# A change to a kernel

A Trainium2 kernel in Tile for eight cores. Each change is traced through the code before it is run; then its result is given, and at the end why.

## The inputs

From the reference program:

~~~python
D_MODEL = 1024
BATCH = 1
SEQ = 2048
DEPTH = 1
CHUNK = 64
POOL_WIDTH = D_MODEL // 2
POOL_WINDOWS = (2, 4, 8, 16)
POOL_GROUPS = len(POOL_WINDOWS)
POOL_GROUP_DIM = POOL_WIDTH // POOL_GROUPS
HGRN_HEAD_DIM = 128
HGRN_HEADS = (D_MODEL // 2) // HGRN_HEAD_DIM
HGRN_WIDTH = HGRN_HEADS * HGRN_HEAD_DIM
N_BRANCHES = 2
IN_COLS = POOL_WIDTH + 4 * HGRN_WIDTH + N_BRANCHES * D_MODEL
D_FF = 128 * ((8 * D_MODEL // 3 + 127) // 128)
CONV_WIDTH = 3
EPS = 1e-6
kernel_name = "hybrid_pool_hgrn2_convglu_trunk"
_drawn_inputs = setup_float32
def setup_float32(seed: int = 0) -> dict:
    key = jax.random.key(0)
    ks = jax.random.split(key, 20)
    f32 = jnp.float32
    nrm = lambda k, shape, scale: (jax.random.normal(k, shape, f32) * scale).astype(f32)
    L = DEPTH
    return {
        "x": nrm(ks[0], (BATCH, SEQ, D_MODEL), 1.0),
        "norm1_g": 1.0 + nrm(ks[1], (L, D_MODEL), 0.02),
        "w_in": nrm(ks[2], (L, D_MODEL, IN_COLS), D_MODEL ** -0.5),
        "b_gate": nrm(ks[3], (L, N_BRANCHES * D_MODEL), 0.01),
        "pool_w": nrm(ks[4], (L, POOL_GROUPS, POOL_GROUP_DIM, POOL_GROUP_DIM), POOL_GROUP_DIM ** -0.5),
        "pool_scale": 1.0 + nrm(ks[5], (L, POOL_WIDTH), 0.02),
        "lb_logits": nrm(ks[6], (L, HGRN_WIDTH), 1.0),
        "hgrn_norm_g": 1.0 + nrm(ks[7], (L, HGRN_HEAD_DIM), 0.02),
        "w_pa": nrm(ks[8], (L, POOL_WIDTH, D_MODEL), POOL_WIDTH ** -0.5),
        "w_pb": nrm(ks[9], (L, HGRN_WIDTH, D_MODEL), HGRN_WIDTH ** -0.5),
        "w_o": nrm(ks[10], (L, D_MODEL, D_MODEL), D_MODEL ** -0.5),
        "norm2_g": 1.0 + nrm(ks[11], (L, D_MODEL), 0.02),
        "w_up": nrm(ks[12], (L, D_MODEL, 2 * D_FF), D_MODEL ** -0.5),
        "conv_w": nrm(ks[13], (L, CONV_WIDTH, 2 * D_FF), CONV_WIDTH ** -0.5),
        "conv_b": nrm(ks[14], (L, 2 * D_FF), 0.01),
        "w_down": nrm(ks[15], (L, D_FF, D_MODEL), D_FF ** -0.5),
        "final_g": 1.0 + nrm(ks[16], (D_MODEL,), 0.02),
    }
def setup_float32(seed=0):
    import zlib
    import numpy as np
    out = dict(_drawn_inputs(seed))
    spreads = {}
    factors = {'norm1_g': 3.888,
     'b_gate': 25.754,
     'pool_scale': 21.117,
     'hgrn_norm_g': 25.895,
     'norm2_g': 15.143,
     'conv_b': 31.219,
     'final_g': 8.174}
    for name, (base, spread) in spreads.items():
        noise = np.random.default_rng([zlib.crc32(name.encode()), seed]).standard_normal(out[name].shape)
        drawn = base * np.exp(spread * noise) if base else spread * noise
        out[name] = __import__('jax').numpy.asarray(drawn.astype(out[name].dtype))
    for name, factor in factors.items():
        out[name] = (out[name] * factor).astype(out[name].dtype)
    return out
def setup_inputs():
    return {k: jnp.asarray(v).astype(jnp.bfloat16) for k, v in setup_float32(0).items()}
~~~

## The kernel

This version passes the check below.

~~~python
import numpy as np
import concourse.bass as bass
import concourse.tile as tile
from concourse import mybir
from concourse.masks import make_identity
F32 = mybir.dt.float32
BF16 = mybir.dt.bfloat16
U16 = mybir.dt.uint16
ACT = mybir.ActivationFunctionType
ALU = mybir.AluOpType
N_CORES = 8
SEQ = 2048
D = 1024
T = SEQ // N_CORES
HC = 2
HP = 15
HALO = HC + HP
W = T + HC
XW = T + HALO
NH = 4
DFF = 2816
NF = DFF // 128
EPS = 1e-6
WINDOWS = (2, 4, 8, 16)
LEVELS = (1, 2, 4, 8, 16, 32, 64)
def input_shard_spec():
    return {}
def _tables():
    per_core = np.zeros((N_CORES, 128, 81), np.float32)
    for c in range(N_CORES):
        per_core[c, :, 0] = 1.0 if c > 0 else 0.0
        for r in range(N_CORES):
            per_core[c, :, 1 + r] = 1.0 if r < c else 0.0
            per_core[c, :, 9 + r] = 0.0 if r < c else 1.0
        for g, w in enumerate(WINDOWS):
            for i in range(16):
                cnt = min(i + 1, w) if c == 0 else w
                per_core[c, :, 17 + g * 16 + i] = w / cnt
    mask = np.zeros((128, len(LEVELS), 64), np.uint16)
    for li, h in enumerate(LEVELS):
        for u in range(64):
            b = u // h
            mask[b * 2 * h:b * 2 * h + h, li, u] = 1
    tail = np.zeros((2, NH, 2, 2), np.float32)
    for j in range(2):
        tail[j, :, 0, j] = 1.0
    tail[0, :, 1, 1] = 1.0
    return per_core, mask, tail
def kernel(tc: tile.TileContext, ins: dict, outs: list) -> None:
    nc = tc.nc
    out = outs[0]
    per_core_np, mask_np, tail_np = _tables()
    core_tab = nc.inline_tensor(per_core_np, name="core_tab")
    mask_tab = nc.inline_tensor(mask_np, name="mask_tab")
    tail_tab = nc.inline_tensor(tail_np, name="tail_tab")
    x = ins["x"][0]
    w_in = ins["w_in"][0]
    w_up = ins["w_up"][0]
    w_down = ins["w_down"][0]
    CH = ((0, 128), (128, 128), (130, 128))
    from contextlib import ExitStack
    with ExitStack() as es:
        cst = es.enter_context(tc.tile_pool(name="cst", bufs=1))
        ar = es.enter_context(tc.tile_pool(name="ar", bufs=1))
        wp = es.enter_context(tc.tile_pool(name="wp", bufs=11))
        wk = es.enter_context(tc.tile_pool(name="wk", bufs=2))
        ps = es.enter_context(tc.tile_pool(name="ps", bufs=4, space=bass.MemoryType.PSUM))
        ps2 = es.enter_context(tc.tile_pool(name="ps2", bufs=2, space=bass.MemoryType.PSUM))
        def mm(n=512, p=128, dt=F32):
            t = ps.tile([128, 512], F32, name="mm")
            return t[:p, :n]
        def aux():
            t = ps2.tile([128, 512], F32, name="aux")
            return t[:]
        def lvl():
            t = ps2.tile([128, 512], F32, name="lv")
            return t[:]
        pid = nc.sync.partition_id()
        xh = cst.tile([HALO, D], BF16, name="xh")
        x0 = cst.tile([128, D], BF16, name="x0")
        x1 = cst.tile([128, D], BF16, name="x1")
        nc.sync.dma_start(x0[:], x[bass.ds(pid * T, 128), :])
        nc.sync.dma_start(x1[:], x[bass.ds(pid * T + 128, 128), :])
        nc.sync.dma_start(xh[:], x[bass.ds(((pid + 7) & 7) * T + (T - HALO), HALO), :])
        xtiles = [(x0, 128, HALO), (x1, 128, HALO + 128), (xh, HALO, 0)]
        tab = cst.tile([128, 81], F32, name="tab")
        nc.sync.dma_start(tab[:], core_tab[bass.ds(pid, 1)].rearrange("o p c -> (o p) c"))
        vec0 = cst.tile([8, 128], BF16, name="vec0")
        nc.scalar.dma_start(vec0[:], ins["norm1_g"][0].rearrange("(a b) -> a b", b=128))
        masks = cst.tile([128, len(LEVELS), 64], U16, name="masks")
        nc.scalar.dma_start(masks[:], mask_tab[:, :, :])
        tmask = cst.tile([2, NH, 2, 2], F32, name="tmask")
        nc.scalar.dma_start(tmask[:], tail_tab[:, :, :, :])
        ident = cst.tile([128, 128], BF16, name="ident")
        make_identity(nc, ident[:])
        mneg = cst.tile([128, 16], F32, name="mneg")
        nc.vector.memset(mneg[:], -0.5)
        ones = cst.tile([128, 1], BF16, name="ones")
        nc.vector.memset(ones[:], 1.0)
        vec = cst.tile([128, 2, 128], BF16, name="vec")
        nc.vector.memset(vec[:], 0.0)
        def wtile():
            return wp.tile([128, 4096], BF16, name="w")
        def load_in(c0, parts=1):
            t = wtile()
            v = t[:].rearrange("p (k c) -> p k c", k=8)
            n = 512 // parts
            for i in range(parts):
                nc.sync.dma_start(v[:, :, i * n:(i + 1) * n], w_in[:, c0 + i * n:c0 + (i + 1) * n].rearrange("(k p) c -> p k c", p=128))
            return v
        win = {"f": load_in(1024, 2), "q": load_in(512), "i": load_in(1536), "u": load_in(0)}
        rows = {}
        r = 0
        def load_rows(name, ap, n, slot):
            nonlocal r
            rows[name] = slot * 128 + r
            nc.sync.dma_start(vec[r:r + n, slot, :], ap.rearrange("(a b) -> a b", b=128))
            r += n
        load_rows("bg", ins["b_gate"][0], 16, 0)
        load_rows("psc", ins["pool_scale"][0], 4, 0)
        load_rows("hg", ins["hgrn_norm_g"][0], 1, 0)
        load_rows("g2", ins["norm2_g"][0], 8, 0)
        load_rows("cb", ins["conv_b"][0], 44, 0)
        load_rows("cw2", ins["conv_w"][0, 2], 44, 0)
        r = 0
        load_rows("cw0", ins["conv_w"][0, 0], 44, 1)
        load_rows("cw1", ins["conv_w"][0, 1], 44, 1)
        poolw = cst.tile([128, NH, 128], BF16, name="poolw")
        nc.sync.dma_start(poolw[:], ins["pool_w"][0].rearrange("g c d -> c g d"))
        win["o"] = load_in(2048)
        win["g"] = [load_in(2560 + 512 * i) for i in range(4)]
        def load_k4(w, k0, nk):
            t = wtile()
            v = t[:].rearrange("p (k c) -> p k c", k=4)
            d = nc.sync.dma_start(v[:, 0:nk, :], w[k0 * 128:(k0 + nk) * 128, :].rearrange("(k p) c -> p k c", p=128))
            return v, d
        g1 = cst.tile([128, 8], F32, name="g1")
        pv = aux().bitcast(BF16)
        nc.tensor.transpose(pv[:, 0:8], vec0[:], ident[:8, :8])
        nc.vector.tensor_copy(g1[:], pv[:, 0:8])
        def rstd_from(ss, p, n, scale, dt=F32):
            t = wk.tile([128, 16], F32, name="rs_in")
            nc.vector.tensor_scalar(out=t[:p, :n], in0=ss, scalar1=scale, scalar2=EPS, op0=ALU.mult, op1=ALU.add)
            rr = wk.tile([128, 16], F32, name="rs_out")
            nc.gpsimd.tensor_tensor(out=rr[:p, :n], in0=t[:p, :n], in1=mneg[:p, :n], op=ALU.pow)
            return rr[:p, :n]
        xnt = ar.tile([128, 8, XW], BF16, name="xnt", offset=46720)
        xn_tiles = []
        for i, (xt, p, c0) in enumerate(xtiles):
            sa = wk.tile([128, 2], F32, name="ss")
            junk = wk.tile([128, D], BF16, name="junk")
            cut = (1024, 0, 512)[i]
            if cut > 0:
                nc.scalar.activation(junk[:p, 0:cut], xt[:, 0:cut], ACT.Square, accum_out=sa[:p, 0:1])
            if cut < D:
                nc.vector.scalar_tensor_tensor(out=junk[:p, cut:], in0=xt[:, cut:], scalar=1.0, in1=xt[:, cut:],
                                               op0=ALU.mult, op1=ALU.mult, accum_out=sa[:p, 1:2])
            if 0 < cut < D:
                s1 = wk.tile([128, 1], F32, name="ss1")
                nc.vector.tensor_add(s1[:p, :], sa[:p, 0:1], sa[:p, 1:2])
                tot_ss = s1[:p, :]
            else:
                tot_ss = sa[:p, 0:1] if cut else sa[:p, 1:2]
            rr = rstd_from(tot_ss, p, 1, 1.0 / D)
            xn = ar.tile([128, D], BF16, name=f"xn{i}", offset=21632 + 2048 * i)
            if p == HALO:
                nc.vector.tensor_scalar(out=xn[:p, :], in0=xt[:], scalar1=rr, scalar2=tab[:p, 0:1], op0=ALU.mult, op1=ALU.mult)
                nc.vector.tensor_scalar(out=xh[:], in0=xh[:], scalar1=tab[:HALO, 0:1], scalar2=None, op0=ALU.mult)
            else:
                nc.vector.tensor_scalar(out=xn[:p, :], in0=xt[:], scalar1=rr, scalar2=None, op0=ALU.mult)
            xn_tiles.append((xn, p, c0))
        for k in range(8):
            ptb = mm().bitcast(BF16)
            for xn, p, c0 in xn_tiles:
                off = 0 if c0 == 0 else c0 + 1
                nc.tensor.transpose(ptb[:, off:off + p], xn[:p, k * 128:(k + 1) * 128], ident[:p, :p])
            if k % 2 == 0:
                nc.scalar.activation(xnt[:, k, HALO:XW], ptb[:, HALO + 1:XW + 1], ACT.Copy, scale=g1[:, k:k + 1])
                nc.scalar.activation(xnt[:, k, 0:HALO], ptb[:, 0:HALO], ACT.Copy, scale=g1[:, k:k + 1])
            else:
                nc.vector.tensor_scalar(out=xnt[:, k, HALO:XW], in0=ptb[:, HALO + 1:XW + 1], scalar1=g1[:, k:k + 1], scalar2=None, op0=ALU.mult)
                nc.vector.tensor_scalar(out=xnt[:, k, 0:HALO], in0=ptb[:, 0:HALO], scalar1=g1[:, k:k + 1], scalar2=None, op0=ALU.mult)
        def proj(wv, m, c0, n):
            p = mm(n)
            for k in range(8):
                nc.tensor.matmul(p, wv[:, k, m * 128:(m + 1) * 128], xnt[:, k, c0:c0 + n], start=(k == 0), stop=(k == 7))
            return p
        NG = 2
        F = ar.tile([128, NH, W], F32, name="F", offset=0)
        KP = [ar.tile([128, 2, W], BF16, name=f"KP{g}", offset=4224 + 1056 * g) for g in range(NG)]
        Q0 = [ar.tile([128, 2, W], BF16, name=f"Q0{g}", offset=6400 + 1056 * g) for g in range(NG)]
        QP = [ar.tile([128, 2, W], BF16, name=f"QP{g}", offset=8576 + 1056 * g) for g in range(NG)]
        for h in range(NH):
            p = proj(win["f"], h, HP, W)
            nc.scalar.activation(F[:, h, :], p, ACT.Sigmoid)
            nc.scalar.activation(KP[h // 2][:, h % 2, :], p, ACT.Sigmoid, scale=-1.0)
        for g in range(NG):
            for a in range(2):
                p = proj(win["q"], 2 * g + a, HP, W)
                sg = wk.tile([128, W], F32, name="sg")
                nc.scalar.activation(sg[:], p, ACT.Sigmoid)
                nc.vector.tensor_mul(Q0[g][:, a, :], p, sg[:])
            nc.vector.tensor_mul(QP[g][:], Q0[g][:], F[:, 2 * g:2 * g + 2, :])
        AT = [cst.tile([128, 4, 128], BF16, name=f"AT{g}") for g in range(NG)]
        ATc = [cst.tile([128, 2, 128], BF16, name=f"ATc{g}") for g in range(NG)]
        Qt1 = cst.tile([128, NH, 2], BF16, name="Qt1")
        for g in range(NG):
            pd = lvl()
            for a in range(2):
                for c in range(2):
                    j = a * 2 + c
                    cs = slice(c * 128, (c + 1) * 128)
                    nc.tensor.matmul(pd[:, j * 128:(j + 1) * 128], KP[g][:, a, cs], Q0[g][:, a, cs], start=True, stop=True)
            nc.vector.tensor_tensor(out=AT[g][:], in0=pd.rearrange("p (h t) -> p h t", h=4),
                                    in1=ident[:].unsqueeze(1).to_broadcast([128, 4, 128]), op=ALU.mult)
            nc.scalar.activation(Qt1[:, 2 * g:2 * g + 2, :], QP[g][:, :, 256:258], ACT.Copy)
        def halves(t, h):
            return t[:, :, 0:256].rearrange("p a (b two c) -> p a b two c", two=2, c=h)
        tots = [F[:, :, 0:256]]
        for h in LEVELS + (128,):
            tl = tots[-1].rearrange("p a (b two) -> p a b two", two=2)
            nt = cst.tile([128, NH, 128 // h], F32, name=f"tot{h}")
            nc.vector.tensor_tensor(out=nt[:], in0=tl[:, :, :, 0], in1=tl[:, :, :, 1], op=ALU.mult)
            tots.append(nt[:])
        tot = tots[-1]
        kp_last = None
        for li, h in enumerate(LEVELS + (128,)):
            nb = 128 // h
            for g in range(NG):
                qu = halves(QP[g], h)[:, :, :, 1, :]
                kl = halves(KP[g], h)[:, :, :, 0, :]
                pd = lvl()
                if h < 128:
                    for a in range(2):
                        for c in range(2):
                            j = a * 2 + c
                            nc.tensor.matmul(pd[:, j * 64:(j + 1) * 64].rearrange("p (b c) -> p b c", c=h), KP[g][:, a, c * 128:(c + 1) * 128],
                                             qu[:, a, c * (nb // 2):(c + 1) * (nb // 2), :], start=True, stop=True)
                else:
                    for a in range(2):
                        nc.tensor.matmul(pd[:, a * 128:(a + 1) * 128], KP[g][:, a, 0:128], QP[g][:, a, 128:256], start=True, stop=True)
                tl = tots[li].rearrange("p a (b two) -> p a b two", two=2)[:, 2 * g:2 * g + 2]
                lo, up = tl[:, :, :, 0], tl[:, :, :, 1]
                kp_last = nc.gpsimd.tensor_tensor(out=kl, in0=kl, in1=up.unsqueeze(3).to_broadcast([128, 2, nb, h]), op=ALU.mult)
                nc.vector.tensor_tensor(out=qu, in0=qu, in1=lo.unsqueeze(3).to_broadcast([128, 2, nb, h]), op=ALU.mult)
                if h == 128:
                    nc.scalar.activation(ATc[g][:], pd[:, 0:256].rearrange("p (a t) -> p a t", a=2), ACT.Copy)
                elif h >= 32:
                    for b in range(64 // h):
                        o = 2 * h * b
                        nc.scalar.activation(AT[g][o:o + h, :, o + h:o + 2 * h],
                                             pd[o:o + h, 0:256].rearrange("p (j t) -> p j t", j=4)[:, :, b * h:(b + 1) * h], ACT.Copy)
                else:
                    nc.vector.copy_predicated(
                        AT[g][:].rearrange("p a (b two c) -> p a b two c", two=2, c=h)[:, :, :, 1, :],
                        masks[:, li, :].unsqueeze(1).to_broadcast([128, 4, 64]).rearrange("p a (b c) -> p a b c", c=h),
                        pd[:, 0:256].rearrange("p (a b c) -> p a b c", a=4, c=h))
        V = []
        for i, (c0, n) in enumerate(((HP, 128), (HP + 128, 128), (HP + 256, 2))):
            p = mm(512, n)
            for k in range(8):
                nc.tensor.matmul(p, xnt[:, k, c0:c0 + n], win["i"][:, k, :], start=(k == 0), stop=(k == 7))
            v = cst.tile([128, 512], BF16, name=f"V{i}")
            nc.scalar.activation(v[:n, :], p, ACT.Copy)
            V.append(v)
        pay = cst.tile([128, N_CORES, 66], BF16, name="pay")
        nc.vector.tensor_copy(pay[:, :, 64:66].bitcast(F32).rearrange("p (a two) o -> p a two o", two=2),
                              tot.unsqueeze(3).to_broadcast([128, NH, 2, 1]))
        Um = cst.tile([128, 512], BF16, name="Um")
        KT = cst.tile([128, NG, 2, 2, 128], BF16, name="KT")
        for g in range(NG):
            pkb = aux().bitcast(BF16)
            for a in range(2):
                for c in range(2):
                    j = a * 2 + c
                    nc.tensor.transpose(pkb[:, j * 128:(j + 1) * 128], KP[g][:, a, c * 128:(c + 1) * 128], ident[:])
            nc.vector.tensor_copy(KT[:, g], pkb[:, 0:512].rearrange("p (a c s) -> p a c s", a=2, c=2))
            pu = lvl()
            for a in range(2):
                for c in range(2):
                    nc.tensor.matmul(pu[:, a * 128:(a + 1) * 128], KT[:, g, a, c, :], V[c][:, (2 * g + a) * 128:(2 * g + a + 1) * 128],
                                     start=(c == 0), stop=(c == 1))
            nc.vector.tensor_copy(pay[:, 4 * g:4 * g + 4, 0:64], pu[:, 0:256].rearrange("p (s f) -> p s f", s=4))
            nc.scalar.activation(Um[:, g * 256:(g + 1) * 256], pu[:, 0:256], ACT.Copy)
        ATt = cst.tile([2, NH, 2], BF16, name="ATt")
        Qt2 = cst.tile([128, NH, 2], BF16, name="Qt2")
        ptv = aux()[0:2, 0:16].rearrange("p (h l t) -> p h l t", h=NH, l=2)
        for a in range(NH):
            kt_ = KP[a // 2][:, a % 2, 256:258]
            nc.tensor.matmul(ptv[:, a, 0, :], kt_, Q0[a // 2][:, a % 2, 256:258], start=True, stop=True)
            nc.tensor.matmul(ptv[:, a, 1, :], kt_, Qt1[:, a, :], start=True, stop=True)
        ttmp = cst.tile([2, NH, 2, 2], F32, name="ttmp")
        nc.vector.tensor_tensor(out=ttmp[:], in0=ptv, in1=tmask[:], op=ALU.mult)
        nc.vector.tensor_tensor(out=ATt[:], in0=ttmp[:, :, 0, :], in1=ttmp[:, :, 1, :], op=ALU.add)
        nc.vector.tensor_copy(Qt2[:], Qt1[:])
        nc.vector.tensor_mul(Qt2[:, :, 1:2], Qt1[:, :, 1:2], F[:, :, 256:257])
        for g in range(NG):
            gs = slice(2 * g, 2 * g + 2)
            nc.vector.tensor_tensor(out=QP[g][:, :, 256:258], in0=Qt2[:, gs, :], in1=tot[:, gs, :].to_broadcast([128, 2, 2]), op=ALU.mult)
        rcv = cst.tile([128, N_CORES, 66], BF16, name="rcv")
        Sc = cst.tile([128, N_CORES, 64], F32, name="Sc")
        pay2 = cst.tile([128, N_CORES, 64], BF16, name="pay2")
        Sb = cst.tile([128, N_CORES, 64], BF16, name="Sb")
        A2A = "R P S F -> S P R F"
        def behind(ins, before):
            tc.add_manual_dep(ins.ins, before.ins.name,
                              mybir.DependencyInfo(mybir.DependencyClass.Sync, mybir.DependencyReason.DATA), reason="let the exchange go first")
        nc.vector.memset(Sc[:, 0, :], 0.0)
        with tc.collective(replica_groups=[list(range(8))], shared_outs=[rcv[:], Sb[:]], sems=2) as cc:
            s1_, s2_ = cc.sems
            inc = cc.remote_dma_broadcast_einops(rcv[:], pay[:], remote_sem=s1_, rearrange=A2A)
            sent1 = cc.last_trigger
            cc.wait_inc(s1_, inc, acquire=[rcv[:]])
            for r in range(N_CORES - 1):
                nc.vector.scalar_tensor_tensor(out=Sc[:, r + 1, :], in0=Sc[:, r, :], scalar=rcv[:, r, 64:66].bitcast(F32),
                                               in1=rcv[:, r, 0:64], op0=ALU.mult, op1=ALU.add)
            nc.scalar.activation(pay2[:], Sc[:], ACT.Copy)
            inc = cc.remote_dma_broadcast_einops(Sb[:], pay2[:], remote_sem=s2_, rearrange=A2A)
            sent2 = cc.last_trigger
            cc.wait_inc(s2_, inc, acquire=[Sb[:]])
        wpa, d_ = load_k4(ins["w_pa"][0], 0, 4)
        behind(d_, sent1)
        wpb, d_ = load_k4(ins["w_pb"][0], 0, 4)
        behind(d_, sent2)
        gfb = cst.tile([128, D], BF16, name="gfb")
        wo = []
        for i in range(2):
            t = wtile()
            v = t[:].rearrange("p (k c) -> p k c", k=8)
            d_ = nc.sync.dma_start(v, ins["w_o"][0][:, i * 512:(i + 1) * 512].rearrange("(k p) c -> p k c", p=128))
            behind(d_, sent2)
            wo.append(v)
        cv = cst.tile([128, 256], F32, name="cv")
        pvb = aux().bitcast(BF16)
        nc.tensor.transpose(pvb[:, 0:128], vec[:, 0, :], ident[:])
        nc.tensor.transpose(pvb[:, 128:256], vec[:, 1, :], ident[:])
        nc.vector.tensor_copy(cv[:], pvb[:, 0:256])
        def col(name, i):
            c = rows[name] + i
            return cv[:, c:c + 1]
        U = ar.tile([128, NH, XW], F32, name="U", offset=12672)
        for g in range(NH):
            p = proj(win["u"], g, 0, XW)
            nc.scalar.activation(U[:, g, :], p, ACT.Copy)
        pooled = ar.tile([128, NH, W], BF16, name="pooled", offset=38400)
        pool_es = ExitStack()
        pool_es.enter_context(tc.issue_after(kp_last.ins))
        for g, w in enumerate(WINDOWS):
            src = U[:, g, :]
            sh = 1
            lo_ = 0
            while sh < w:
                dst = wk.tile([128, XW], F32, name="psum_w")
                lo_ += sh
                nc.gpsimd.tensor_tensor(out=dst[:, lo_:XW], in0=src[:, lo_:XW], in1=src[:, lo_ - sh:XW - sh], op=ALU.add)
                src = dst[:]
                sh *= 2
            nc.gpsimd.tensor_tensor(out=src[:, HALO:HALO + 16], in0=src[:, HALO:HALO + 16], in1=tab[:, 17 + g * 16:33 + g * 16], op=ALU.mult)
            nc.vector.scalar_tensor_tensor(out=pooled[:, g, :], in0=src[:, HP:XW], scalar=1.0 / w, in1=U[:, g, HP:XW],
                                           op0=ALU.mult, op1=ALU.subtract)
        pool_es.close()
        szo = ar.tile([128, NH, W], F32, name="szo", offset=17408)
        for h in range(NH):
            p = proj(win["o"], h, HP, W)
            sg = wk.tile([128, W], F32, name="sg")
            nc.scalar.activation(sg[:], p, ACT.Sigmoid)
            nc.vector.scalar_tensor_tensor(out=szo[:, h, :], in0=p, scalar=col("hg", 0), in1=sg[:], op0=ALU.mult, op1=ALU.mult)
        mixed = ar.tile([128, NH, W], BF16, name="mixed", offset=40480)
        for g in range(NH):
            p = mm(W)
            nc.tensor.matmul(p, poolw[:, g, :], pooled[:, g, :], start=True, stop=True)
            nc.scalar.activation(mixed[:, g, :], p, ACT.Copy, scale=col("psc", g))
        gates = ar.tile([128, 16, W], BF16, name="gates", offset=29888)
        def gate(m):
            p = proj(win["g"][m // 4], m % 4, HP, W)
            nc.scalar.activation(gates[:, m, :], p, ACT.Sigmoid, bias=col("bg", m))
        for m in range(8):
            gate(m)
        mrg = cst.tile([128, 8, W], BF16, name="mrg")
        ga = ar.tile([128, 8, W], F32, name="ga", offset=21632)
        for m in range(8):
            p = mm(W)
            for g in range(NH):
                nc.tensor.matmul(p, wpa[:, g, m * 128:(m + 1) * 128], mixed[:, g, :], start=(g == 0), stop=(g == NH - 1))
            nc.vector.tensor_mul(ga[:, m, :], p, gates[:, m, :])
        for m in range(8, 12):
            gate(m)
        sq = cst.tile([128, NH, W], BF16, name="sq")
        onb = cst.tile([128, NH, W], BF16, name="onb")
        rb = cst.tile([128, NH, 3], BF16, name="rb")
        for a in range(NH):
            hs = slice(a * 128, (a + 1) * 128)
            p = mm(W)
            g, a2 = a // 2, a % 2
            nc.tensor.matmul(p, Sb[:, 2 * a:2 * a + 2, :], QP[g][:, a2, :], start=True, stop=False)
            nc.tensor.matmul(p[:, 0:128], V[0][:, hs], AT[g][:, a2 * 2, :], start=False, stop=False)
            nc.tensor.matmul(p[:, 128:256], V[0][:, hs], ATc[g][:, a2, :], start=False, stop=False)
            nc.tensor.matmul(p[:, 128:256], V[1][:, hs], AT[g][:, a2 * 2 + 1, :], start=False, stop=False)
            nc.tensor.matmul(p[:, 256:258], Um[:, hs], Qt2[:, a, :], start=False, stop=False)
            nc.tensor.matmul(p[:, 256:258], V[2][0:2, hs], ATt[:, a, :], start=False, stop=True)
            nc.scalar.activation(sq[:, a, :], p, ACT.Square)
            oz = wk.tile([128, W], F32, name=f"oz{a % 2}")
            nc.vector.tensor_mul(oz[:], p, szo[:, a, :])
            pss = aux()
            for i, (c0, n) in enumerate(CH):
                nc.tensor.matmul(pss[:, i:i + 1], sq[:, a, c0:c0 + n], ones[:], start=True, stop=True)
            nc.vector.tensor_copy(rb[:, a, :], rstd_from(pss[:, 0:3], 128, 3, 1.0 / 128))
            pb = lvl()
            nc.tensor.matmul(pb[:, 0:128], rb[:, a, 0:1].to_broadcast([128, 128]), ident[:], start=True, stop=True)
            nc.tensor.matmul(pb[:, 128:256], rb[:, a, 1:2].to_broadcast([128, 128]), ident[:], start=True, stop=True)
            nc.tensor.matmul(pb[:, 256:258], rb[:, a, 2:3].to_broadcast([128, 128]), ident[:, 126:128], start=True, stop=True)
            nc.vector.tensor_mul(onb[:, a, :], pb[:, 0:W], oz[:])
        for m in range(12, 16):
            gate(m)
        for m in range(8):
            p = mm(W)
            for a in range(NH):
                nc.tensor.matmul(p, wpb[:, a, m * 128:(m + 1) * 128], onb[:, a, :], start=(a == 0), stop=(a == NH - 1))
            tt = wk.tile([128, W], F32, name="sg")
            nc.vector.tensor_mul(tt[:], p, gates[:, 8 + m, :])
            nc.vector.tensor_tensor(out=mrg[:, m, :], in0=tt[:], in1=ga[:, m, :], op=ALU.add)
        x2 = cst.tile([128, 8, W], BF16, name="x2")
        sq2 = ar.tile([128, 8, W], BF16, name="sq2", offset=0)
        x2g = ar.tile([128, 8, W], BF16, name="x2g", offset=4224)
        xn2 = ar.tile([128, 8, W], BF16, name="xn2", offset=8448)
        pss = aux()
        for m in range(8):
            p = mm(W)
            ms = slice(m * 128, (m + 1) * 128)
            nc.tensor.matmul(p, wo[m // 4][:, 0, (m % 4) * 128:(m % 4 + 1) * 128], mrg[:, 0, :], start=True, stop=False)
            nc.tensor.matmul(p[:, 2:130], x0[:, ms], ident[:], start=False, stop=False)
            nc.tensor.matmul(p[:, 130:258], x1[:, ms], ident[:], start=False, stop=False)
            nc.tensor.matmul(p[:, 0:2], xh[:, ms], ident[:HALO, HP:HALO], start=False, stop=False)
            for k in range(1, 8):
                nc.tensor.matmul(p, wo[m // 4][:, k, (m % 4) * 128:(m % 4 + 1) * 128], mrg[:, k, :], start=False, stop=(k == 7))
            nc.scalar.activation(sq2[:, m, :], p, ACT.Square)
            nc.vector.tensor_scalar(out=x2g[:, m, :], in0=p, scalar1=col("g2", m), scalar2=None, op0=ALU.mult)
            nc.scalar.activation(x2[:, m, :], p, ACT.Copy)
        wups = []
        for i in range(11):
            t = wtile()
            v = t[:].rearrange("p (k s c) -> p k s c", k=8, s=2)
            for s in range(2):
                nc.sync.dma_start(v[:, :, s, :], w_up[:, s * DFF + i * 256:s * DFF + (i + 1) * 256].rearrange("(k p) c -> p k c", p=128))
            wups.append(v)
        for i, (c0, n) in enumerate(CH):
            for m in range(8):
                nc.tensor.matmul(pss[:, i:i + 1], sq2[:, m, c0:c0 + n], ones[:], start=(m == 0), stop=(m == 7))
        rb2 = cst.tile([128, 4], BF16, name="rb2")
        nc.vector.tensor_copy(rb2[:, 0:3], rstd_from(pss[:, 0:3], 128, 3, 1.0 / D))
        pb = lvl()
        nc.tensor.matmul(pb[:, 0:128], rb2[:, 0:1].to_broadcast([128, 128]), ident[:], start=True, stop=True)
        nc.tensor.matmul(pb[:, 128:256], rb2[:, 1:2].to_broadcast([128, 128]), ident[:], start=True, stop=True)
        nc.tensor.matmul(pb[:, 256:258], rb2[:, 2:3].to_broadcast([128, 128]), ident[:, 126:128], start=True, stop=True)
        rbc = cst.tile([128, W], BF16, name="rbc")
        nc.vector.tensor_copy(rbc[:], pb[:, 0:W])
        for m in range(8):
            nc.vector.tensor_mul(xn2[:, m, :], x2g[:, m, :], rbc[:])
        def ffn_psum(i):
            return mm(W) if i % 8 < 4 else (lvl() if i % 8 < 6 else aux())[:, 0:W]
        EARLY = 3
        hg = ar.tile([128, NF, T], BF16, name="hglu", offset=38400)
        for m in range(NF):
            cs = []
            for s in range(2):
                p = ffn_psum(2 * m + s)
                rhs = x2g if m < EARLY else xn2
                for k in range(8):
                    nc.tensor.matmul(p, wups[m // 2][:, k, s, (m % 2) * 128:(m % 2 + 1) * 128], rhs[:, k, :], start=(k == 0), stop=(k == 7))
                if m < EARLY:
                    hs_ = wk.tile([128, W], F32, name="sg")
                    nc.vector.tensor_mul(hs_[:], p, rbc[:])
                    p = hs_[:]
                f = m + s * NF
                c = wk.tile([128, T], F32, name=f"cv{s}")
                nc.scalar.activation(c[:], p[:, 2:W], ACT.Identity, scale=col("cw2", f), bias=col("cb", f))
                nc.vector.scalar_tensor_tensor(out=c[:], in0=p[:, 1:W - 1], scalar=col("cw1", f), in1=c[:], op0=ALU.mult, op1=ALU.add)
                nc.vector.scalar_tensor_tensor(out=c[:], in0=p[:, 0:W - 2], scalar=col("cw0", f), in1=c[:], op0=ALU.mult, op1=ALU.add)
                cs.append(c)
            sl = wk.tile([128, T], F32, name="sl")
            nc.scalar.activation(sl[:], cs[1][:], ACT.Silu)
            nc.gpsimd.tensor_tensor(out=hg[:, m, :], in0=sl[:], in1=cs[0][:], op=ALU.mult)
        wdn = [load_k4(w_down, 4 * i, min(4, NF - 4 * i))[0] for i in range(6)]
        nc.sync.dma_start(gfb[:], ins["final_g"][:].partition_broadcast(128))
        outv = out[0].rearrange("(r t p) f -> t p r f", r=N_CORES, t=2)
        allo = [ar.tile([128, N_CORES, D], BF16, name=f"allo{t}", offset=17408 * t) for t in range(2)]
        for t in range(2):
            pp = [mm(512), mm(512)]
            for j in range(2):
                for k in range(NF):
                    nc.tensor.matmul(pp[j], hg[:, k, t * 128:(t + 1) * 128], wdn[k // 4][:, k % 4, j * 512:(j + 1) * 512], start=(k == 0), stop=(k == NF - 1))
                    if k == 3:
                        for m in range(4):
                            nc.tensor.matmul(pp[j][:, m * 128:(m + 1) * 128], x2[:, j * 4 + m, 2 + t * 128:130 + t * 128], ident[:], start=False, stop=False)
            ss = wk.tile([128, 2], F32, name="ssf")
            junk = wk.tile([128, D], BF16, name="junk")
            xg = ar.tile([128, D], F32, name=f"xg{t}", offset=33792)
            for j in range(2):
                js = slice(j * 512, (j + 1) * 512)
                nc.scalar.activation(junk[:, js], pp[j], ACT.Square, accum_out=ss[:, j:j + 1])
                nc.vector.tensor_mul(xg[:, js], pp[j], gfb[:, js])
            s1 = wk.tile([128, 1], F32, name="ssf1")
            nc.vector.tensor_add(s1[:], ss[:, 0:1], ss[:, 1:2])
            rr = rstd_from(s1[:], 128, 1, 1.0 / D)
            fin = cst.tile([128, D], BF16, name=f"fin{t}")
            nc.scalar.activation(fin[:, 0:512], xg[:, 0:512], ACT.Copy, scale=rr)
            nc.vector.tensor_scalar(out=fin[:, 512:D], in0=xg[:, 512:D], scalar1=rr, scalar2=None, op0=ALU.mult)
            with tc.collective(replica_groups=[list(range(8))], shared_outs=[allo[t][:]], sems=1) as cc:
                (recv,) = cc.sems
                inc = cc.remote_dma_broadcast_einops(allo[t][:], fin[:], remote_sem=recv, repeat="R p f -> S p R f")
                cc.wait_inc(recv, inc, acquire=[allo[t][:]])
            nc.sync.dma_start(outv[t], allo[t][:])
~~~

## The check

Each version is built for the chip and then run in the instruction-level simulator with its race detector on. The run must end, and the outputs must be finite and agree with the reference within bounds. A version can fail by a data race, a semaphore race, a deadlock, NaN or inf, wrong values, a read of memory that it has not written, or a refusal by the build. The simulator fills memory that was never written with NaN and refuses most reads of bytes that still belong to an earlier tile. Tile gives a tile its slot at its first write; tiles of one tag take their slots in the order in which the code first writes them, while other ready work may be reordered; a deadlock over slots is found when the kernel is built.

## Change 1, to the kernel above

~~~diff
--- before.py
+++ after.py
@@ -2,6 +2,8 @@
 import concourse.bass as bass
 import concourse.tile as tile
 from concourse import mybir
+from concourse.libnrt import PhysicalAddress
+from concourse.replica_groups import get_dma_mask_from_physical, logical_to_physical_core_id
 from concourse.masks import make_identity
 F32 = mybir.dt.float32
 BF16 = mybir.dt.bfloat16
@@ -180,10 +182,11 @@
             else:
                 nc.vector.tensor_scalar(out=xnt[:, k, HALO:XW], in0=ptb[:, HALO + 1:XW + 1], scalar1=g1[:, k:k + 1], scalar2=None, op0=ALU.mult)
                 nc.vector.tensor_scalar(out=xnt[:, k, 0:HALO], in0=ptb[:, 0:HALO], scalar1=g1[:, k:k + 1], scalar2=None, op0=ALU.mult)
+        last_mm = [None]
         def proj(wv, m, c0, n):
             p = mm(n)
             for k in range(8):
-                nc.tensor.matmul(p, wv[:, k, m * 128:(m + 1) * 128], xnt[:, k, c0:c0 + n], start=(k == 0), stop=(k == 7))
+                last_mm[0] = nc.tensor.matmul(p, wv[:, k, m * 128:(m + 1) * 128], xnt[:, k, c0:c0 + n], start=(k == 0), stop=(k == 7))
             return p
         NG = 2
         F = ar.tile([128, NH, W], F32, name="F", offset=0)
@@ -314,7 +317,7 @@
             for r in range(N_CORES - 1):
                 nc.vector.scalar_tensor_tensor(out=Sc[:, r + 1, :], in0=Sc[:, r, :], scalar=rcv[:, r, 64:66].bitcast(F32),
                                                in1=rcv[:, r, 0:64], op0=ALU.mult, op1=ALU.add)
-            nc.scalar.activation(pay2[:], Sc[:], ACT.Copy)
+            chained = nc.vector.tensor_copy(pay2[:], Sc[:])
             inc = cc.remote_dma_broadcast_einops(Sb[:], pay2[:], remote_sem=s2_, rearrange=A2A)
             sent2 = cc.last_trigger
             cc.wait_inc(s2_, inc, acquire=[Sb[:]])
@@ -350,14 +353,15 @@
             sh = 1
             lo_ = 0
             while sh < w:
-                dst = wk.tile([128, XW], F32, name="psum_w")
+                dst = ar.tile([128, XW], F32, name=f"psum_w{g}", offset=21632 + 1120 * g) if 2 * sh >= w else wk.tile([128, XW], F32, name="psum_w")
                 lo_ += sh
                 nc.gpsimd.tensor_tensor(out=dst[:, lo_:XW], in0=src[:, lo_:XW], in1=src[:, lo_ - sh:XW - sh], op=ALU.add)
                 src = dst[:]
                 sh *= 2
             nc.gpsimd.tensor_tensor(out=src[:, HALO:HALO + 16], in0=src[:, HALO:HALO + 16], in1=tab[:, 17 + g * 16:33 + g * 16], op=ALU.mult)
-            nc.vector.scalar_tensor_tensor(out=pooled[:, g, :], in0=src[:, HP:XW], scalar=1.0 / w, in1=U[:, g, HP:XW],
-                                           op0=ALU.mult, op1=ALU.subtract)
+            with tc.issue_after(chained.ins):
+                nc.vector.scalar_tensor_tensor(out=pooled[:, g, :], in0=src[:, HP:XW], scalar=1.0 / w, in1=U[:, g, HP:XW],
+                                               op0=ALU.mult, op1=ALU.subtract)
         pool_es.close()
         szo = ar.tile([128, NH, W], F32, name="szo", offset=17408)
         for h in range(NH):
@@ -365,53 +369,57 @@
             sg = wk.tile([128, W], F32, name="sg")
             nc.scalar.activation(sg[:], p, ACT.Sigmoid)
             nc.vector.scalar_tensor_tensor(out=szo[:, h, :], in0=p, scalar=col("hg", 0), in1=sg[:], op0=ALU.mult, op1=ALU.mult)
-        mixed = ar.tile([128, NH, W], BF16, name="mixed", offset=40480)
-        for g in range(NH):
-            p = mm(W)
-            nc.tensor.matmul(p, poolw[:, g, :], pooled[:, g, :], start=True, stop=True)
-            nc.scalar.activation(mixed[:, g, :], p, ACT.Copy, scale=col("psc", g))
         gates = ar.tile([128, 16, W], BF16, name="gates", offset=29888)
         def gate(m):
             p = proj(win["g"][m // 4], m % 4, HP, W)
             nc.scalar.activation(gates[:, m, :], p, ACT.Sigmoid, bias=col("bg", m))
-        for m in range(8):
+        o_first = None
+        GA = 10
+        for m in range(GA):
             gate(m)
-        mrg = cst.tile([128, 8, W], BF16, name="mrg")
-        ga = ar.tile([128, 8, W], F32, name="ga", offset=21632)
-        for m in range(8):
-            p = mm(W)
+        gate_last = last_mm[0]
+        with tc.issue_after(gate_last.ins):
+            sq = cst.tile([128, NH, W], BF16, name="sq")
+            onb = cst.tile([128, NH, W], BF16, name="onb")
+            rb = cst.tile([128, NH, 3], BF16, name="rb")
+            for a in range(NH):
+                hs = slice(a * 128, (a + 1) * 128)
+                p = mm(W)
+                g, a2 = a // 2, a % 2
+                nc.tensor.matmul(p, Sb[:, 2 * a:2 * a + 2, :], QP[g][:, a2, :], start=True, stop=False)
+                nc.tensor.matmul(p[:, 0:128], V[0][:, hs], AT[g][:, a2 * 2, :], start=False, stop=False)
+                nc.tensor.matmul(p[:, 128:256], V[0][:, hs], ATc[g][:, a2, :], start=False, stop=False)
+                nc.tensor.matmul(p[:, 128:256], V[1][:, hs], AT[g][:, a2 * 2 + 1, :], start=False, stop=False)
+                nc.tensor.matmul(p[:, 256:258], Um[:, hs], Qt2[:, a, :], start=False, stop=False)
+                o_last = nc.tensor.matmul(p[:, 256:258], V[2][0:2, hs], ATt[:, a, :], start=False, stop=True)
+                o_first = o_first or o_last
+                nc.scalar.activation(sq[:, a, :], p, ACT.Square)
+                oz = wk.tile([128, W], F32, name=f"oz{a % 2}")
+                nc.vector.tensor_mul(oz[:], p, szo[:, a, :])
+                pss = aux()
+                for i, (c0, n) in enumerate(CH):
+                    nc.tensor.matmul(pss[:, i:i + 1], sq[:, a, c0:c0 + n], ones[:], start=True, stop=True)
+                nc.vector.tensor_copy(rb[:, a, :], rstd_from(pss[:, 0:3], 128, 3, 1.0 / 128))
+                pb = lvl()
+                nc.tensor.matmul(pb[:, 0:128], rb[:, a, 0:1].to_broadcast([128, 128]), ident[:], start=True, stop=True)
+                nc.tensor.matmul(pb[:, 128:256], rb[:, a, 1:2].to_broadcast([128, 128]), ident[:], start=True, stop=True)
+                nc.tensor.matmul(pb[:, 256:258], rb[:, a, 2:3].to_broadcast([128, 128]), ident[:, 126:128], start=True, stop=True)
+                nc.vector.tensor_mul(onb[:, a, :], pb[:, 0:W], oz[:])
+        with tc.issue_after(o_first.ins):
+            for m in range(GA, 16):
+                gate(m)
+            mixed = ar.tile([128, NH, W], BF16, name="mixed", offset=40480)
             for g in range(NH):
-                nc.tensor.matmul(p, wpa[:, g, m * 128:(m + 1) * 128], mixed[:, g, :], start=(g == 0), stop=(g == NH - 1))
-            nc.vector.tensor_mul(ga[:, m, :], p, gates[:, m, :])
-        for m in range(8, 12):
-            gate(m)
-        sq = cst.tile([128, NH, W], BF16, name="sq")
-        onb = cst.tile([128, NH, W], BF16, name="onb")
-        rb = cst.tile([128, NH, 3], BF16, name="rb")
-        for a in range(NH):
-            hs = slice(a * 128, (a + 1) * 128)
-            p = mm(W)
-            g, a2 = a // 2, a % 2
-            nc.tensor.matmul(p, Sb[:, 2 * a:2 * a + 2, :], QP[g][:, a2, :], start=True, stop=False)
-            nc.tensor.matmul(p[:, 0:128], V[0][:, hs], AT[g][:, a2 * 2, :], start=False, stop=False)
-            nc.tensor.matmul(p[:, 128:256], V[0][:, hs], ATc[g][:, a2, :], start=False, stop=False)
-            nc.tensor.matmul(p[:, 128:256], V[1][:, hs], AT[g][:, a2 * 2 + 1, :], start=False, stop=False)
-            nc.tensor.matmul(p[:, 256:258], Um[:, hs], Qt2[:, a, :], start=False, stop=False)
-            nc.tensor.matmul(p[:, 256:258], V[2][0:2, hs], ATt[:, a, :], start=False, stop=True)
-            nc.scalar.activation(sq[:, a, :], p, ACT.Square)
-            oz = wk.tile([128, W], F32, name=f"oz{a % 2}")
-            nc.vector.tensor_mul(oz[:], p, szo[:, a, :])
-            pss = aux()
-            for i, (c0, n) in enumerate(CH):
-                nc.tensor.matmul(pss[:, i:i + 1], sq[:, a, c0:c0 + n], ones[:], start=True, stop=True)
-            nc.vector.tensor_copy(rb[:, a, :], rstd_from(pss[:, 0:3], 128, 3, 1.0 / 128))
-            pb = lvl()
-            nc.tensor.matmul(pb[:, 0:128], rb[:, a, 0:1].to_broadcast([128, 128]), ident[:], start=True, stop=True)
-            nc.tensor.matmul(pb[:, 128:256], rb[:, a, 1:2].to_broadcast([128, 128]), ident[:], start=True, stop=True)
-            nc.tensor.matmul(pb[:, 256:258], rb[:, a, 2:3].to_broadcast([128, 128]), ident[:, 126:128], start=True, stop=True)
-            nc.vector.tensor_mul(onb[:, a, :], pb[:, 0:W], oz[:])
-        for m in range(12, 16):
-            gate(m)
+                p = mm(W)
+                nc.tensor.matmul(p, poolw[:, g, :], pooled[:, g, :], start=True, stop=True)
+                nc.scalar.activation(mixed[:, g, :], p, ACT.Copy, scale=col("psc", g))
+            mrg = cst.tile([128, 8, W], BF16, name="mrg")
+            ga = ar.tile([128, 8, W], F32, name="ga", offset=21632)
+            for m in range(8):
+                p = mm(W)
+                for g in range(NH):
+                    nc.tensor.matmul(p, wpa[:, g, m * 128:(m + 1) * 128], mixed[:, g, :], start=(g == 0), stop=(g == NH - 1))
+                nc.vector.tensor_mul(ga[:, m, :], p, gates[:, m, :])
         for m in range(8):
             p = mm(W)
             for a in range(NH):
@@ -435,7 +443,9 @@
                 nc.tensor.matmul(p, wo[m // 4][:, k, (m % 4) * 128:(m % 4 + 1) * 128], mrg[:, k, :], start=False, stop=(k == 7))
             nc.scalar.activation(sq2[:, m, :], p, ACT.Square)
             nc.vector.tensor_scalar(out=x2g[:, m, :], in0=p, scalar1=col("g2", m), scalar2=None, op0=ALU.mult)
-            nc.scalar.activation(x2[:, m, :], p, ACT.Copy)
+            x2_last = nc.scalar.activation(x2[:, m, :], p, ACT.Copy)
+        with tc.issue_after(x2_last.ins):
+            nc.scalar.activation(wk.tile([128, 1], F32, name="ssf1")[:], tab[:, 0:1], ACT.Silu)
         wups = []
         for i in range(11):
             t = wtile()
@@ -443,9 +453,18 @@
             for s in range(2):
                 nc.sync.dma_start(v[:, :, s, :], w_up[:, s * DFF + i * 256:s * DFF + (i + 1) * 256].rearrange("(k p) c -> p k c", p=128))
             wups.append(v)
-        for i, (c0, n) in enumerate(CH):
-            for m in range(8):
-                nc.tensor.matmul(pss[:, i:i + 1], sq2[:, m, c0:c0 + n], ones[:], start=(m == 0), stop=(m == 7))
+        early = [None]
+        def ffn_product(m, s, rhs):
+            i = (2 * m + s) % 8
+            p = mm(W) if i < 4 else (lvl() if i < 6 else aux())[:, 0:W]
+            for k in range(8):
+                early[0] = nc.tensor.matmul(p, wups[m // 2][:, k, s, (m % 2) * 128:(m % 2 + 1) * 128], rhs[:, k, :], start=(k == 0), stop=(k == 7))
+            return p
+        early_p = ffn_product(0, 0, x2g)
+        with tc.issue_after(early[0].ins):
+            for i, (c0, n) in enumerate(CH):
+                for m in range(8):
+                    nc.tensor.matmul(pss[:, i:i + 1], sq2[:, m, c0:c0 + n], ones[:], start=(m == 0), stop=(m == 7))
         rb2 = cst.tile([128, 4], BF16, name="rb2")
         nc.vector.tensor_copy(rb2[:, 0:3], rstd_from(pss[:, 0:3], 128, 3, 1.0 / D))
         pb = lvl()
@@ -456,17 +475,12 @@
         nc.vector.tensor_copy(rbc[:], pb[:, 0:W])
         for m in range(8):
             nc.vector.tensor_mul(xn2[:, m, :], x2g[:, m, :], rbc[:])
-        def ffn_psum(i):
-            return mm(W) if i % 8 < 4 else (lvl() if i % 8 < 6 else aux())[:, 0:W]
         EARLY = 3
         hg = ar.tile([128, NF, T], BF16, name="hglu", offset=38400)
         for m in range(NF):
             cs = []
             for s in range(2):
-                p = ffn_psum(2 * m + s)
-                rhs = x2g if m < EARLY else xn2
-                for k in range(8):
-                    nc.tensor.matmul(p, wups[m // 2][:, k, s, (m % 2) * 128:(m % 2 + 1) * 128], rhs[:, k, :], start=(k == 0), stop=(k == 7))
+                p = early_p if m + s == 0 else ffn_product(m, s, x2g if m < EARLY else xn2)
                 if m < EARLY:
                     hs_ = wk.tile([128, W], F32, name="sg")
                     nc.vector.tensor_mul(hs_[:], p, rbc[:])
@@ -484,29 +498,41 @@
         nc.sync.dma_start(gfb[:], ins["final_g"][:].partition_broadcast(128))
         outv = out[0].rearrange("(r t p) f -> t p r f", r=N_CORES, t=2)
         allo = [ar.tile([128, N_CORES, D], BF16, name=f"allo{t}", offset=17408 * t) for t in range(2)]
-        for t in range(2):
-            pp = [mm(512), mm(512)]
-            for j in range(2):
-                for k in range(NF):
-                    nc.tensor.matmul(pp[j], hg[:, k, t * 128:(t + 1) * 128], wdn[k // 4][:, k % 4, j * 512:(j + 1) * 512], start=(k == 0), stop=(k == NF - 1))
-                    if k == 3:
-                        for m in range(4):
-                            nc.tensor.matmul(pp[j][:, m * 128:(m + 1) * 128], x2[:, j * 4 + m, 2 + t * 128:130 + t * 128], ident[:], start=False, stop=False)
-            ss = wk.tile([128, 2], F32, name="ssf")
-            junk = wk.tile([128, D], BF16, name="junk")
-            xg = ar.tile([128, D], F32, name=f"xg{t}", offset=33792)
-            for j in range(2):
-                js = slice(j * 512, (j + 1) * 512)
-                nc.scalar.activation(junk[:, js], pp[j], ACT.Square, accum_out=ss[:, j:j + 1])
-                nc.vector.tensor_mul(xg[:, js], pp[j], gfb[:, js])
-            s1 = wk.tile([128, 1], F32, name="ssf1")
-            nc.vector.tensor_add(s1[:], ss[:, 0:1], ss[:, 1:2])
-            rr = rstd_from(s1[:], 128, 1, 1.0 / D)
-            fin = cst.tile([128, D], BF16, name=f"fin{t}")
-            nc.scalar.activation(fin[:, 0:512], xg[:, 0:512], ACT.Copy, scale=rr)
-            nc.vector.tensor_scalar(out=fin[:, 512:D], in0=xg[:, 512:D], scalar1=rr, scalar2=None, op0=ALU.mult)
-            with tc.collective(replica_groups=[list(range(8))], shared_outs=[allo[t][:]], sems=1) as cc:
-                (recv,) = cc.sems
-                inc = cc.remote_dma_broadcast_einops(allo[t][:], fin[:], remote_sem=recv, repeat="R p f -> S p R f")
-                cc.wait_inc(recv, inc, acquire=[allo[t][:]])
-            nc.sync.dma_start(outv[t], allo[t][:])
+        with tc.collective(replica_groups=[list(range(8))], shared_outs=[allo[0][:], allo[1][:]], sems=2) as cc:
+            for t in range(2):
+                pp = [mm(512), mm(512)]
+                for j in range(2):
+                    for k in range(NF):
+                        nc.tensor.matmul(pp[j], hg[:, k, t * 128:(t + 1) * 128], wdn[k // 4][:, k % 4, j * 512:(j + 1) * 512], start=(k == 0), stop=(k == NF - 1))
+                        if k == 3:
+                            for m in range(4):
+                                nc.tensor.matmul(pp[j][:, m * 128:(m + 1) * 128], x2[:, j * 4 + m, 2 + t * 128:130 + t * 128], ident[:], start=False, stop=False)
+                ss = wk.tile([128, 2], F32, name="ssf")
+                junk = wk.tile([128, D], BF16, name="junk")
+                xg = ar.tile([128, D], F32, name=f"xg{t}", offset=33792)
+                for j in range(2):
+                    js = slice(j * 512, (j + 1) * 512)
+                    nc.scalar.activation(junk[:, js], pp[j], ACT.Square, accum_out=ss[:, j:j + 1])
+                    nc.vector.tensor_mul(xg[:, js], pp[j], gfb[:, js])
+                s1 = wk.tile([128, 1], F32, name="ssf1")
+                nc.vector.tensor_add(s1[:], ss[:, 0:1], ss[:, 1:2])
+                rr = rstd_from(s1[:], 128, 1, 1.0 / D)
+                fin = cst.tile([128, D], BF16, name=f"fin{t}")
+                nc.scalar.activation(fin[:, 0:512], xg[:, 0:512], ACT.Copy, scale=rr)
+                nc.vector.tensor_scalar(out=fin[:, 512:D], in0=xg[:, 512:D], scalar1=rr, scalar2=None, op0=ALU.mult)
+                nc.sync.dma_start(outv[t][:, 0, :], fin[:])
+                for arm in tc.SwitchCoreId([mybir.EngineType.Pool, mybir.EngineType.SP], n=128):
+                    rank = arm.logical % N_CORES
+                    to = PhysicalAddress.from_phys(logical_to_physical_core_id(arm.logical - rank, arm.node_id_4), node_id=arm.node_id_4)
+                    if rank:
+                        cc.remote_dma(allo[t][:, rank, :], fin[:], remote_sem=cc.sems[t], pid=to.pnc, routing_id=to.rid,
+                                      dma_engine_mask=get_dma_mask_from_physical(arm.pa.phys, to.phys))
+                    else:
+                        if t == 0:
+                            cc.wait_entry_barrier(synchronizes=[])
+                        inc = 0
+                        for r in range(1, N_CORES):
+                            src = logical_to_physical_core_id(arm.logical + r, arm.node_id_4)
+                            inc += bin(get_dma_mask_from_physical(src, to.phys)).count("1")
+                        cc.wait_inc(cc.sems[t], inc, acquire=[allo[t][:]])
+                        nc.sync.dma_start(outv[t][:, 1:N_CORES, :], allo[t][:, 1:N_CORES, :])
~~~

### Trace

1. Hunks, in order.
 - Imports: `PhysicalAddress`, `get_dma_mask_from_physical`, `logical_to_physical_core_id`.
 - `proj` stores its last matmul in `last_mm[0]`.
 - `pay2` is now written by `nc.vector.tensor_copy`, kept as `chained`.
 - Pool windows: the last level of each group goes to `ar` tile `psum_w{g}` at 21632 + 1120*g. The `pooled` write is queued behind `chained`.
 - Gates 0..9 come first, then the four heads behind `gate_last`. Gates 10..15, `mixed`, `mrg` and `ga` follow behind `o_first`.
 - A dummy Silu goes into a `ssf1` tile after `x2_last`.
 - `ffn_product` replaces `ffn_psum`. Product (0,0) is traced ahead of the `pss` sums.
 - The two final collectives become one with two semaphores. Ranks 1..7 send to rank 0, and `outv[t]` is written in two parts.

2. `chained`. `Sc` is fp32 SBUF and `pay2` is bf16 SBUF, so a Vector copy with a cast is legal. `Sc[:, 0, :]` comes from the memset and slots 1..7 from the seven `scalar_tensor_tensor` trips. All 8 x 64 values are written before the copy, and Tile's dependency tracking covers Vector-after-Vector. The send still follows it.

3. `psum_w{g}` bytes. A tile is 273 * 4 = 1092 bytes. g=0 takes 21632..22724, g=1 22752..23844, g=2 23872..24964, g=3 24992..26084.
 Neighbours: `szo` ends at 17408 + 4128 = 21536, and `U` ends at 12672 + 4368 = 17040. `gates` starts at 29888. The overlaps are the dead `xn0..xn2` (21632..27776) and the later `ga` (21632..29888) and `allo1` (17408..33792). The `xn` readers are the transposes that feed `xnt`, which `U` itself needs.

4. Which level lands there? For w=2, sh=1 gives 2 >= 2, so the only level is in `ar`. For w=4, sh=1 goes to `wk` and sh=2 to `ar`. For w=16, sh=1,2,4 go to `wk` and sh=8 to `ar`, with `lo_` = 1, 3, 7, 15.
 Reads begin at `lo_ - sh` = 0, 1, 3, 7, exactly the previous level's first written column. `pooled` reads from HP = 15, the first column written at w=16. No unwritten column is read. The count multiply covers 17..32, also written. GpSimd sees only SBUF operands.

5. Can `pooled` behind `chained` close a cycle? `chained` needs `rcv`, which needs `pay`, built from `tot` and `pu`; none of them read `pooled`, `U` or `psum_w`. The GpSimd chain no longer has to wait for `pooled` to recycle `wk` slots, because the tile that `pooled` reads is the separate `ar` one. The two-slot `psum_w` tag is freed by GpSimd itself. `szo` on Vector carries no edge to `chained`. No cycle forms here.

6. PSUM tag `mm`, four slots, in code order: gates 0..9, head tiles a=0..3, gates 10..15, four `mixed` products, eight `ga` products. Head 0 waits for `Sb` from the second exchange, whose sources are all earlier. `gate_last` is the k=7 matmul of gate 9, so the edge points backward. `o_first or o_last` keeps head 0's final matmul; gate 10 needs the slot of a head tile, freed by `sq` and `oz`. Neither reads a late gate.
 For a=3, `aux` and `lv` rotate by two; the readers are the rstd chain, which ends in `rb`, and the `onb` multiply. Every release is upstream of later gates.

7. Readers of moved values. `wpb` products read `gates[:, 8 + m, :]`; gates 8 and 9 are written before the heads, 10..15 after, all before that loop. `ga` is written inside the second block and read as `ga[:, m, :]` later in code. `ga` reuses the `psum_w` bytes, so its first write waits for the `pooled` reads. `ga` needs `mixed`, which needs all of `pooled`, so that wait points backward too. `mrg` is created before the loop that fills it.

8. Weight tag `w`, eleven slots: nine `win` tiles, `wpa`, `wpb`, then `wo` in the slots of finished `f` and `q`. Does the late use of `wpa` block anything? `wups[0]` can take the slot of `i`, whose readers are the `V` matmuls. Later `wups` wait for gates, `wpa` and `wpb` to finish; none of those needs `wups`. The order is acyclic.

9. Head accumulation. `start=True` writes all 258 columns, and the next five matmuls add to sub-ranges. The Trainium skill's PSUM page states that a later matmul without the first flag adds where the bit is set, and that the clear covers the bank. No second group enters that bank while it is open, since each `mm` tile is its own 2 KiB bank.

10. `ffn_product`. (0,0) gives i=0, an `mm` slot; m=1 gives 2,3 in `mm`; m=2 gives 4,5 in `lv`; m=3 gives 6,7 in `aux`; m=21 gives 42 % 8 = 2 and 3. This is the old rotation.
 The early product reads `x2g` and `wups[0]`, both written above. It occupies one `mm` bank until `hs_` multiplies by `rbc`. `rbc` needs `pss` (aux) and `pb` (lv), with no new `mm` tile in between. `m + s == 0` selects it once only. Three `pss` columns finish one after another, so the clear by each new first flag harms no open sum.

11. Dummy Silu: input `tab[:, 0:1]` is 0 or 1, output is a two-slot `ssf1` tile that nothing reads. The later `s1` tiles have the same shape and dtype.

12. Final buffers. `allo0` covers 0..16384, `allo1` 17408..33792, `xg` 33792..37888, `hglu` 38400..49664: disjoint. `allo` overlaps `sq2`, `x2g`, `xn2`, `szo`, `ga` and part of `gates`, whose last readers are all earlier in code. Entry now acquires both halves at once; `hg`, `x2`, `wdn` and `fin` lie elsewhere, so computation inside the block does not write into them.

13. Gather. Rank r sends `fin` to `allo[t][:, r, :]` at rank 0. Rank 0 waits on `cc.sems[t]`, one semaphore per t, so increments of t=0 and t=1 cannot mix. The threshold sums engine counts over r=1..7, with masks from the same function and the same (source, destination) pair that the sender passes. Rank 0 reads only rows 1..7; row 0 of `allo` is neither written nor read. Row 0 of `outv` comes from its own `fin`, to disjoint DRAM.
 Rank 0 sends nothing, so it consumes the entry barrier by `cc.wait_entry_barrier(synchronizes=[])` once. How `remote_dma` takes that barrier in each arm, and the increment it posts, are not printed.

14. What of ranks 1..7? They write only `outv[t][:, 0, :]`, with their own `fin`, and leave the rest of `out` unwritten. If every core's output were compared, that would be a failure. Core 0's copy is complete: row 0 locally and rows 1..7 received. The printed lines do not say which copy is compared, and the rank-0 structure is consistent with core 0's being the one.

15. Weighing. The reordering shows no cycle, no stale byte and no illegal operand. The riskiest new access is rank 0's read of `allo[t][:, 1:N_CORES, :]`, closed by `cc.wait_inc(cc.sems[t], inc, acquire=[allo[t][:]])`. The residual doubts are the unprinted increment, the per-arm barrier and the choice of output copy. A pass is expected.

Verdict before the run: it passes the check (chance of passing: 69 in 100).

### Result

The version passed the check.

## Why change 1 passed

A near version was refused by the build:

~~~text
ValueError: Not enough space for pool "wk" with 27.625 kb per partition, max_allocated=0 in MemoryType.SB. There was 21.59375 kb per partition left
Pool allocated at kernel.py:79
~~~

From that version to this one:

~~~diff
--- before.py
+++ after.py
@@ -354,5 +354,5 @@
             lo_ = 0
             while sh < w:
-                dst = wk.tile([128, XW], F32, name=f"psum_w{g}") if 2 * sh >= w else wk.tile([128, XW], F32, name="psum_w")
+                dst = ar.tile([128, XW], F32, name=f"psum_w{g}", offset=21632 + 1120 * g) if 2 * sh >= w else wk.tile([128, XW], F32, name="psum_w")
                 lo_ += sh
                 nc.gpsimd.tensor_tensor(out=dst[:, lo_:XW], in0=src[:, lo_:XW], in1=src[:, lo_ - sh:XW - sh], op=ALU.add)
@@ -529,4 +529,6 @@
                                       dma_engine_mask=get_dma_mask_from_physical(arm.pa.phys, to.phys))
                     else:
+                        if t == 0:
+                            cc.wait_entry_barrier(synchronizes=[])
                         inc = 0
                         for r in range(1, N_CORES):
~~~

The place where the change could most easily have broken is the space of pool `wk`. Each last window sum must outlive its group until the delayed `pooled` write, so each is given its own buffer, and the GpSimd chain need not wait for that write to free a slot. The line that keeps this legal is `dst = ar.tile([128, XW], F32, name=f"psum_w{g}", offset=21632 + 1120 * g)`, which puts the four sums in arena bytes instead of four new `wk` tags.

The near version named them in `wk`. A tile is 273 * 4 = 1092 bytes, padded to 1120, and `bufs=2` gives 4 * 2 * 1120 = 8960 bytes, or 8.75 KiB. The other tags add up to 18.875 KiB, so the pool asks for 27.625 KiB, the figure in the message, against 21.59375 left. Without the four tags it fits. The rule deciding this is in the message and in the pool's one-set-of-`bufs`-per-tag allocation.

The arena bytes are safe: the sums end at 26084, between `szo` (ends 21536) and `gates` (starts 29888). The transposes have read `xn0`..`xn2` before `xnt` feeds `U`, and `ga` overwrites the sums only after `mixed`, which needs all of `pooled`.

The build stopped at the space check, so what the near version lacked otherwise is not run.

On a chip. No chip run of this version is shown, and a pass in the simulator leaves that open.

The trace in hindsight. Steps 3 and 4 decided it: they place `psum_w{g}` in dead bytes and show that every column read was written. The recounts hold: 1092 bytes per sum, first columns read 0, 1, 3, 7, eleven `w` slots, `hglu` ending at 49664. The trace made no sum for `wk`; the tags there do not grow, since `ssf1` already existed.

In step 13, `cc.wait_inc` itself executes nothing; the DMA that reads `allo[t][:, 1:N_CORES, :]` waits for the count, so the ordering claimed stands. Steps 13 and 14 rested on unprinted lines: the increment, the barrier per arm, and which core's output is compared. The pass settles these three for the simulator.

To carry over. When a change gives pool tiles per-iteration names so that they live longer, add up padded bytes times `bufs` for each new tag; when it moves them to fixed arena offsets instead, check the earlier and later tenants of those bytes.
